# A change to a kernel

A Trainium2 kernel in raw Bass. Each change is traced through the code before it is run; then its result is given, and at the end why.

## The inputs

From the reference program:

~~~python
D_MODEL = 1024
BATCH = 1
SEQ = 256
DEPTH = 1
CHUNK = 64
N_MEM = 256
EPS = 1e-6
SB_HEADS = 8
SB_HEAD_DIM = 64
SB_WIDTH = SB_HEADS * SB_HEAD_DIM
SB_Q_BLOCK = 128
GDN_HEADS = 4
GDN_HEAD_DIM = 128
GDN_WIDTH = GDN_HEADS * GDN_HEAD_DIM
CONV_WIDTH = 4
X_HEADS = 4
X_HEAD_DIM = D_MODEL // X_HEADS
PEER_HEADS = 8
PEER_KEYS = 128
PEER_EXPERTS = PEER_KEYS * PEER_KEYS
PEER_TOPK = 16
PEER_QDIM = 256
PEER_TOKEN_BLOCK = 128
IN_SPLIT_SIZES = (SB_WIDTH, SB_WIDTH, SB_WIDTH, GDN_WIDTH, GDN_WIDTH, GDN_WIDTH, GDN_WIDTH,
                  GDN_HEADS, GDN_HEADS, D_MODEL, D_MODEL)
IN_COLS = 3 * SB_WIDTH + 4 * GDN_WIDTH + 2 * GDN_HEADS + 2 * D_MODEL
GLA_HEADS = 4
GLA_DK = 128
GLA_DV = 128
GLA_LOWRANK = 16
GLA_TAU = 16.0
GLA_QK = GLA_HEADS * GLA_DK
GLA_V = GLA_HEADS * GLA_DV
SGU_GROUPS = 4
SGU_GROUP_DIM = 128
SGU_BLOCK = 128
SGU_W = SGU_GROUPS * SGU_GROUP_DIM
PEER_DKEY = 256
PEER_NKEYS = 128
PEER_EXPERTS_2 = PEER_NKEYS * PEER_NKEYS
def setup_inputs(seed=0):
    out = dict(first_inputs(seed))
    for name, value in second_inputs(seed + 1).items():
        if name != "x":
            out[name + "_2"] = value
    return out
def setup_inputs(seed=0):
    import zlib
    import numpy as np
    out = dict(_drawn_inputs(seed))
    spreads = {}
    factors = {'g_cross': 3.327,
     'g_mem': 2.79,
     'gla_norm_g_2': 67.424,
     'sgu_ln_g_2': 154.462,
     'sgu_ln_b_2': 156.218,
     'sgu_b_2': 74.261,
     'g_peer': 3.065,
     'norm2_g_2': 21.175}
    for name, (base, spread) in spreads.items():
        noise = np.random.default_rng([zlib.crc32(name.encode()), seed]).standard_normal(out[name].shape)
        drawn = base * np.exp(spread * noise) if base else spread * noise
        out[name] = __import__('jax').numpy.asarray(drawn.astype(out[name].dtype))
    for name, factor in factors.items():
        out[name] = (out[name] * factor).astype(out[name].dtype)
    return out
~~~

## The kernel

This version passes the check below. Parts that the changes do not touch are left out, as marked.

~~~python
from contextlib import ExitStack
import concourse.bass as bass
from concourse import mybir
ALU = mybir.AluOpType
ACT = mybir.ActivationFunctionType
AX = mybir.AxisListType
F32 = mybir.dt.float32
F32R = mybir.dt.float32r
I32 = mybir.dt.int32
U32 = mybir.dt.uint32
P = 128
S = 256
NT = S // P
# ... lines 14 to 46 left out
        self.sem, self.base, self.n = sem, 0, 0
    def up(self, by=1):
        self.n += by
        return by
    def at(self, k):
        return self.base + k
class Core:
# ... lines 54 to 59 left out
        self.ps = ctx.enter_context(nc.psum_tensor("ps", [P, BANKS, BANK], F32))
# ... lines 61 to 119 left out
    def high(self, act, upto):
        while self.high_parts < upto:
# ... lines 122 to 129 left out
            self.nc.scalar.activation(self.part(self.w_hi, m, b), self.raw_part(m, b),
                                      ACT.Copy).then_inc(self.named("weights_high").sem, 1)
# ... lines 132 to 135 left out
            v.wait_ge(self.named("weights_high").sem, self.low_parts + 1)
# ... lines 137 to 142 left out
class Filler:
    def __init__(self, K, src, units, dsts):
        self.K, self.src, self.units, self.dsts = K, src, units, dsts
# ... lines 146 to 150 left out
    def matmuls(self, pe, chunks):
        K = self.K
        ps, mm = K.ps, K.nc.tensor.matmul
        done = K.named("projected")
        for _n in range(min(chunks, CHUNKS * len(self.units) - self.chunk)):
            u, part = divmod(self.chunk, CHUNKS)
            m, (c, quarter) = self.units[u], divmod(part, CHUNKS // 2)
            hi, lo = K.split_weights(m)
# ... lines 159 to 162 left out
            for i in (2 * quarter, 2 * quarter + 1):
                for p, (w, x) in enumerate(((hi, self.src[0]), (hi, self.src[1]), (lo, self.src[0]))):
# ... lines 165 to 169 left out
    def evacuate(self, act, op=ACT.Copy):
# ... lines 171 to 175 left out
def stage_setup(K, A):
    nc = K.nc
    ps = K.ps
# ... lines 179 to 182 left out
    with nc.Block() as block:
# ... lines 184 to 201 left out
        def _(pool):
# ... lines 203 to 211 left out
            fill(K.ident[:, :], 0.0)
            keep(K.ident[:, :], [[-1, P]], 0, 1, ALU.not_equal, 1.0)
# ... lines 214 to 243 left out
        def _(pe):
            pe.wait_ge(const.sem, const.at(1))
            pe.wait_ge(params_in.sem, 16 * 7)
            nc.tensor.transpose(ps[:, 0, 0:K.NPROW], K.prow[0:K.NPROW, :], K.ident[0:K.NPROW, 0:K.NPROW])
            for n in range(4):
                last = nc.tensor.transpose(ps[:, 1, n * P:(n + 1) * P], K.sgu_raw[:, n, :], K.ident[:, :])
            last.then_inc(params_ps.sem, params_ps.up())
        @block.vector
        def _(v):
# ... lines 253 to 256 left out
            for b in range(2):
                r = slice(b * CH, (b + 1) * CH)
                for dst, src in ((K.id64, K.ident), (K.up64, K.upper), (K.low64, K.lower)):
# ... lines 260 to 270 left out
def stage_norm(K, items, sp_extra=None):
    nc = K.nc
    ps = K.ps
    sq_act, sq_vec, std, inv = K.named("mean_square_act"), K.named("mean_square_vec"), K.named("std"), K.named("inv_std")
    normed, t_ps = K.named("normed"), K.named("transposed_psum")
    t_act, t_vec = K.named("transposed_act"), K.named("transposed_vec")
    x_in = K.named("x_in")
    N = len(items)
    jobs = [(n, t, half) for n, it in enumerate(items) if it[2] is not None for t in range(NT) for half in range(2)]
    with ExitStack() as ctx, nc.Block() as block:
# ... lines 281 to 294 left out
        def _(act):
# ... lines 296 to 303 left out
            for j, (n, t, half) in enumerate(jobs):
                act.wait_ge(t_ps.sem, t_ps.at(j + 1))
                nc.scalar.activation(items[n][2][0][:, half * 4:half * 4 + 4, t * P:(t + 1) * P],
                                     ps[:, j, :].rearrange("p (k t) -> p k t", k=4),
                                     ACT.Copy).then_inc(t_act.sem, t_act.up())
        @block.vector
        def _(v):
# ... lines 311 to 326 left out
            for j, (n, t, half) in enumerate(jobs):
                v.wait_ge(t_act.sem, t_act.at(j + 1))
                hi, lo = (x[:, half * 4:half * 4 + 4, t * P:(t + 1) * P] for x in items[n][2])
                nc.vector.tensor_tensor(lo, ps[:, j, :].rearrange("p (k t) -> p k t", k=4), hi.bitcast(F32),
                                        ALU.subtract).then_inc(t_vec.sem, t_vec.up())
        @block.tensor
        def _(pe):
            for j, (n, t, half) in enumerate(jobs):
                pe.wait_ge(normed.sem, normed.at(NT * n + t + 1))
                for k in range(4):
                    last = nc.tensor.transpose(ps[:, j, k * P:(k + 1) * P],
                                               items[n][1][:, t, (half * 4 + k) * P:(half * 4 + k + 1) * P], K.ident[:, :])
# ... lines 339 to 341 left out
def cols_jobs(K, units, src, dst, op, engine, arg=None, scale=1.0):
# ... lines 343 to 354 left out
def rows_jobs(K, units, src, dst, op, engine, scale=1.0):
# ... lines 356 to 361 left out
def stage_project(K, jobs, splits=(), split_waits={}, conv=None, norm_next=False, sigmoid=None):
    nc = K.nc
    ps = K.ps
# ... lines 365 to 382 left out
        K.used_at[job[1]] = done.n + j + 1
    prefetch = min(last_unit + 2, len(K.units))
    with nc.Block() as block:
# ... lines 386 to 394 left out
        def _(pe):
            for j, (kind, n, src, off, m, k, dst, op, e, arg, scale) in enumerate(jobs):
                kt = K.units[n][1]
                hi, lo = K.split_weights(n)
# ... lines 399 to 401 left out
                for c in range(k):
                    for i in range(kt):
# ... lines 404 to 407 left out
                        for p, (w, x) in enumerate(((hi, x_hi), (hi, x_lo), (lo, x_hi))):
# ... lines 409 to 417 left out
        def _(act):
            def operand(upto):
                for s in range(s_hi.n - s_hi.base, len(splits)):
# ... lines 421 to 425 left out
                    nc.scalar.activation(x_hi[:, :, :], src[:, :, :], ACT.Copy).then_inc(s_hi.sem, s_hi.up())
# ... lines 427 to 491 left out
def stage_stick_breaking(K, qT, kT, v_rows, o_pair, fill):
    nc = K.nc
    ps = K.ps
# ... lines 495 to 500 left out
    with ExitStack() as ctx, nc.Block() as block:
# ... lines 502 to 571 left out
        def _(act):
# ... lines 573 to 593 left out
            for g in range(NG):
                act.wait_ge(o_ps.sem, o_ps.at(g + 1))
                ac.activation(o_pair[0][:, 2 * g:2 * g + 2, :], ps[:, 2 * g:2 * g + 2, 0:S], ACT.Copy).then_inc(o_out.sem, o_out.up())
# ... lines 597 to 625 left out
def stage_delta_rule(K, cv, gzT, ba, o_pair, fill, gate, x_rows):
    nc = K.nc
    ps = K.ps
    sg = K.named
    NB = NT * GH
    with ExitStack() as ctx, nc.Block() as block:
# ... lines 632 to 635 left out
        def half(b):
            return slice(b * CH, (b + 1) * CH)
        sq = K.XN.rearrange("p t (h s) -> p (t h) s", s=S)
        osq = K.XN.rearrange("p t (h s) -> p t h s", h=GH)[:, :, :, 0:P]
        kr, vr = sb("kr", [P, NT, GH, P]), sb("vr", [P, NT, GH, P])
        last = fill.units[-1]
# ... lines 642 to 708 left out
        def _(v):
# ... lines 710 to 781 left out
            for n in range(NCH - 1):
                T, b = divmod(n, 2)
                if n:
                    v.wait_ge(ws_ps.sem, ws_ps.at(n))
                    v.wait_ge(sol_out.sem, sol_out.at(T + 1))
                    ve.tensor_tensor(u_[half(b), T, :, :], u_[half(b), T, :, :], bank4(2)[half(b)],
# ... lines 788 to 803 left out
            ve.tensor_tensor(u_[half(1), NT - 1, :, :], u_[half(1), NT - 1, :, :], bank4(2)[half(1)],
# ... lines 805 to 819 left out
        def _(act):
# ... lines 821 to 829 left out
            for T in range(NT):
                act.wait_ge(rows_ps.sem, rows_ps.at(T + 1))
                ac.activation(vr[:, T, :, :], bank4(4 + T), ACT.Copy).then_inc(rows_out.sem, rows_out.up())
# ... lines 833 to 850 left out
            for T in range(NT):
                act.wait_ge(kt_ps.sem, kt_ps.at(T + 1))
                ac.activation(kr[:, T, :, :], bank4(4 + T), ACT.Copy).then_inc(kt_out.sem, kt_out.up())
# ... lines 854 to 858 left out
            for n in range(1, len(LEVELS)):
                for T in range(NT):
# ... lines 861 to 865 left out
                    ac.activation(ZT[:, T, :, :], half4(3 * T), ACT.Copy).then_inc(z_out.sem, z_out.up())
            for T in range(NT):
                act.wait_ge(sol_ps.sem, sol_ps.at(T + 1))
                ac.activation(u_[:, T, :, :], bank4(3 * T), ACT.Copy).then_inc(sol_out.sem, sol_out.up())
            act.wait_ge(w_ps.sem, w_ps.at(1))
            for b in (1, 0):
                ac.activation(wT[:, b, :, :, :], ps[:, 1 + 3 * b, :].rearrange("p (t h c) -> p t h c", t=NT, h=GH),
                              ACT.Copy).then_inc(w_out.sem, w_out.up())
            fill.evacuate(act)
            K.high(act, PARTS * (fill.units[6] + 1))
            for n in range(NCH):
                T, b = divmod(n, 2)
                act.wait_ge(o_ps.sem, o_ps.at(n + 1))
                ac.activation(oT[:, :, n * CH:(n + 1) * CH], half4(3 * (n % 2)), ACT.Copy).then_inc(o_out.sem, o_out.up())
# ... lines 880 to 893 left out
            for T in range(NT):
                tt = slice(T * P, (T + 1) * P)
                act.wait_ge(o_gated.sem, o_gated.at(T + 1))
                ac.activation(o_pair[0][:, :, tt], oT[:, :, tt], ACT.Copy).then_inc(o_high.sem, o_high.up())
# ... lines 898 to 901 left out
        def _(pe):
            mm = nc.tensor.matmul
            tr = nc.tensor.transpose
            for T in range(NT):
                for h in range(GH):
                    last = tr(ps[:, 4 + T, h * P:(h + 1) * P], v_[:, h, T * P:(T + 1) * P], K.ident[:, :])
# ... lines 908 to 926 left out
            for T in range(NT):
                for h in range(GH):
                    for b in range(2):
                        c = (T * GH + h) * CH
                        last = mm(ps[half(b), 0, c:c + CH], gb[half(b), T, h, 0:CH], K.up64[half(b), :], start=True, stop=True)
            last.then_inc(gc_ps.sem, gc_ps.up())
            fill.matmuls(pe, 6)
            for n, (ready, done) in enumerate(((k_n, gram_k), (q_n, gram_q))):
                pe.wait_ge(ready.sem, ready.at(1))
                rhs_ = (k_, q_)[n]
                for T in range(NT):
                    for h in range(GH):
                        for b in range(2):
                            c, s = (T * GH + h) * CH, slice(T * P + b * CH, T * P + (b + 1) * CH)
                            last = mm(ps[half(b), 2 + n, c:c + CH], k_[:, h, s], rhs_[:, h, s], start=True, stop=True)
                last.then_inc(done.sem, done.up())
            for T in range(NT):
                for h in range(GH):
                    last = tr(ps[:, 4 + T, h * P:(h + 1) * P], k_[:, h, T * P:(T + 1) * P], K.ident[:, :])
# ... lines 946 to 949 left out
            for T in range(NT):
                for h in range(GH):
                    for b in range(2):
                        c = (T * GH + h) * CH
                        last = mm(ps[:, b, c:c + CH], gb[half(b), T, h, :], K.up64[half(b), :], start=True, stop=True)
            last.then_inc(gc_all.sem, gc_all.up())
            for T in range(NT):
# ... lines 957 to 960 left out
                for h in range(GH):
                    for b in range(2):
                        last = mm(ps[half(b), 3 * T + 2, h * CH:(h + 1) * CH], Q_[half(b), 0, T, h, :], K.id64[half(b), :],
# ... lines 964 to 968 left out
            for n in range(1, len(LEVELS)):
                for T in range(NT):
# ... lines 971 to 975 left out
                    for h in range(GH):
                        for b in range(2):
                            last = mm(ps[half(b), 3 * T, h * CH:(h + 1) * CH], Q_[half(b), n, T, h, :], XT[half(b), T, h, :],
# ... lines 979 to 981 left out
                for T in range(NT):
# ... lines 983 to 985 left out
                    for h in range(GH):
                        for b in range(2):
                            last = mm(ps[half(b), 3 * T + 2, h * CH:(h + 1) * CH], X_[half(b), T, h, :], ZT[half(b), T, h, :],
                                      start=True, stop=True)
                    last.then_inc(xT_ps.sem, xT_ps.up())
                    if n < len(LEVELS) - 1:
                        if T == 0 and n == 1:
                            pe.wait_ge(kt_out.sem, kt_out.at(NT))
                        for h in range(GH):
                            for b in range(2):
                                last = mm(ps[half(b), 3 * T + 1, h * CH:(h + 1) * CH], ZT[half(b), T, h, :], X_[half(b), T, h, :],
# ... lines 997 to 1002 left out
            for T in range(NT):
                pe.wait_ge(xT_out.sem, xT_out.at(NT * (len(LEVELS) - 1) + T + 1))
                for h in range(GH):
                    for b in range(2):
                        last = mm(ps[half(b), 3 * T, h * P:(h + 1) * P], XT[half(b), T, h, :], vb[half(b), T, h, :],
                                  start=True, stop=True)
                last.then_inc(sol_ps.sem, sol_ps.up())
            for T in range(NT):
                for h in range(GH):
                    for b in range(2):
                        c = (T * GH + h) * CH
                        last = mm(ps[:, 1 + 3 * b, c:c + CH], kbe[half(b), T, h, :], XT[half(b), T, h, :], start=True, stop=True)
            last.then_inc(w_ps.sem, w_ps.up())
            for n in range(NCH):
                T, b = divmod(n, 2)
                pe.wait_ge(sol_out.sem, sol_out.at(T + 1))
                if n:
# ... lines 1020 to 1024 left out
                    for h in range(GH):
                        last = mm(ps[half(b), 2, h * P:(h + 1) * P], wT[:, b, T, h, :], states[:, (n - 1) % 2, h, :],
# ... lines 1027 to 1030 left out
                if n < NCH - 1:
                    for h in range(GH):
                        last = mm(ps[:, 5, h * P:(h + 1) * P], kd[half(b), T, h, :], u_[half(b), T, h, :], start=True, stop=True)
# ... lines 1034 to 1041 left out
                for h in range(GH):
# ... lines 1043 to 1045 left out
                    last = mm(o, u_[half(b), T, h, :], e_up[half(b), T, h, :], start=n == 0, stop=True)
# ... lines 1047 to 1057 left out
def stage_cross_attention(K, qT, kT, v_rows, o_pair):
    nc = K.nc
    ps = K.ps
# ... lines 1061 to 1065 left out
    with ExitStack() as ctx, nc.Block() as block:
# ... lines 1067 to 1071 left out
        def _(pe):
# ... lines 1073 to 1079 left out
            for T in range(NT):
                pe.wait_ge(w_rdy.sem, w_rdy.at(T + 1))
                for m in range(NM // P):
                    for h in range(XH):
                        last = nc.tensor.transpose(ps[:, 4 + 2 * T + m, h * P:(h + 1) * P], pr[:, T, h, m * P:(m + 1) * P],
                                                   K.ident[:, :])
# ... lines 1086 to 1117 left out
        def _(act):
# ... lines 1119 to 1124 left out
            for c in range(KD // 2):
                act.wait_ge(o_ps.sem, o_ps.at(c + 1))
                nc.scalar.activation(o_pair[0][:, 2 * c:2 * c + 2, :], ps[:, c, :].rearrange("p (c s) -> p c s", s=S),
                                     ACT.Copy).then_inc(o_out.sem, o_out.up())
    K.end_stage()
def stage_gla_sgu(K, qT, kr, vr, rT, alT, suT, sv, ya_pair, yb_pair):
    nc = K.nc
    ps = K.ps
# ... lines 1133 to 1138 left out
    with ExitStack() as ctx, nc.Block() as block:
# ... lines 1140 to 1143 left out
        St = sb("S", [P, NCH, GH, P])
# ... lines 1145 to 1147 left out
        yaT, ybT = (K.XN[:, n, :].rearrange("p (h s) -> p h s", h=GH) for n in range(2))
# ... lines 1149 to 1243 left out
        def _(act):
# ... lines 1245 to 1262 left out
            ac.activation(yaT[:, :, :], o, ACT.Copy).then_inc(o_out.sem, o_out.up())
# ... lines 1264 to 1269 left out
            for n, (y, pair) in enumerate(((ybT, yb_pair), (yaT, ya_pair))):
                act.wait_ge(y_made.sem, y_made.at(1 + n))
                ac.activation(pair[0], y[:, :, :], ACT.Copy).then_inc(y_high.sem, y_high.up())
    K.end_stage()
def stage_peer(K, units, wq, sk, nkeys, sk_dma, table_u, table_v, gelu):
    nc = K.nc
    ps = K.ps
# ... lines 1277 to 1281 left out
    nb = -(-nkeys // 4)
    sq_act, sq_vec, std, inv, normed, t_ps, t_act, t_vec = (sg(n) for n in (
        "mean_square_act", "mean_square_vec", "std", "inv_std", "normed", "transposed_psum", "transposed_act", "transposed_vec"))
    sk_ps, sk_out, q_out, s_ps, s_out = (sg("key_" + n) for n in ("psum", "T", "query", "scores", "scores_out"))
# ... lines 1286 to 1288 left out
        K.used_at[m] = done.n + p + 1
# ... lines 1290 to 1297 left out
    with ExitStack() as ctx, nc.Block() as block:
# ... lines 1299 to 1312 left out
        K.raw_query = sb("raw_query", [P, UNIT])
        ub = K.wring.rearrange("p a b -> p (a b)").rearrange("p (r d) -> p r d", d=D)
        vbuf = sb("v", [P, RING, D])
        uj = (sb("uj", [P, D])[:, :], K.XN[:, 0, :])
# ... lines 1317 to 1342 left out
        def _(v):
# ... lines 1344 to 1356 left out
                    after(1)
                    ve.max_index(ti[:, 0, 0:8], tv[:, 0, 0:8], hs[:, 0, :]).then_inc(tk.sem, 1)
                    ve.match_replace(hs2[:, 0, :], tv[:, 0, 0:8], hs[:, 0, :], NEG).then_inc(tk.sem, 1)
                elif part == 1:
                    after(2)
                    ve.max_index(ti[:, 1, 0:8], tv[:, 1, 0:8], hs[:, 1, :]).then_inc(tk.sem, 1)
                    ve.match_replace(hs2[:, 1, :], tv[:, 1, 0:8], hs[:, 1, :], NEG).then_inc(tk.sem, 1)
                    after(4)
                    ve.max(tv[:, 0, 8:16], hs2[:, 0, :]).then_inc(tk.sem, 1)
                    after(6)
                    ve.max(tv[:, 1, 8:16], hs2[:, 1, :]).then_inc(tk.sem, 1)
                elif part == 2:
                    after(7)
                    ve.max_index(ti[:, 0, 8:16], tv[:, 0, 8:16], hs2[:, 0, :]).then_inc(tk.sem, 1)
                    after(8)
                    ve.max_index(ti[:, 1, 8:16], tv[:, 1, 8:16], hs2[:, 1, :]).then_inc(tk.sem, 1)
                    ve.tensor_tensor(cand[:, :, :], tv[:, 0, :].unsqueeze(2).to_broadcast([P, TOPK, TOPK]),
                                     tv[:, 1, :].unsqueeze(1).to_broadcast([P, TOPK, TOPK]), ALU.add).then_inc(tk.sem, 1)
                elif part == 3:
                    after(11)
                    ve.max(bv[:, 0:8], c1).then_inc(tk.sem, 1)
                    ve.tensor_copy(tf[:, :, :], ti[:, :, :]).then_inc(tk.sem, 1)
                    after(12)
                    ve.max_index(bp[:, 0:8], bv[:, 0:8], c1).then_inc(tk.sem, 1)
                    ve.match_replace(c2, bv[:, 0:8], c1, NEG).then_inc(tk.sem, 1)
                elif part == 4:
                    after(15)
                    ve.max(bv[:, 8:16], c2).then_inc(tk.sem, 1)
                    after(16)
                    ve.max_index(bp[:, 8:16], bv[:, 8:16], c2).then_inc(tk.sem, 1)
                    if g >= SHIFTS:
                        v.wait_ge(g_exp.sem, g_exp.at(g - SHIFTS + 1))
                    ve.tensor_scalar(shifted[:, g % SHIFTS, :], bv[:, :], bv[:, 0:1], None, ALU.subtract).then_inc(tk.sem, 1)
                elif part == 5:
                    after(17)
                    ve.tensor_scalar(pp[:, 0, :], bp[:, :], 4, None, ALU.logical_shift_right).then_inc(tk.sem, 1)
                    ve.tensor_scalar(pp[:, 1, :], bp[:, :], TOPK - 1, None, ALU.bitwise_and).then_inc(tk.sem, 1)
                    after(20)
                    ve.tensor_copy(pf[:, :, :], pp[:, :, :]).then_inc(tk.sem, 1)
                elif part == 6:
                    after(21)
                    for a in range(2):
                        ve.tensor_tensor(eq[:, a, :, :], pf[:, a, :].unsqueeze(2).to_broadcast([P, TOPK, TOPK]),
                                         K.iota16[:, :].unsqueeze(1).to_broadcast([P, TOPK, TOPK]), ALU.is_equal).then_inc(tk.sem, 1)
                    for a in range(2):
                        after(22 + a)
                        ve.tensor_tensor(eq[:, a, :, :], eq[:, a, :, :], tf[:, a, :].unsqueeze(1).to_broadcast([P, TOPK, TOPK]),
                                         ALU.mult).then_inc(tk.sem, 1)
                else:
                    after(25)
                    ve.tensor_reduce(sel[:, :, :], eq[:, :, :, :], AX.X, ALU.add).then_inc(tk.sem, 1)
                    after(26)
                    ve.scalar_tensor_tensor(out=sel[:, 0, :], in0=sel[:, 0, :], scalar=float(NK), in1=sel[:, 1, :],
                                            op0=ALU.mult, op1=ALU.add).then_inc(tk.sem, 1)
                    after(27)
                    ve.tensor_copy(idx[:, T, h * TOPK:(h + 1) * TOPK], sel[:, 0, :]).then_inc(picked.sem, 1)
            def weigh(g):
                v.wait_ge(g_exp.sem, g_exp.at(g + 1))
                ve.reciprocal(ginv[:, g % 2:g % 2 + 1], gsum[:, g % 2:g % 2 + 1]).then_inc(g_inv.sem, 1)
                if g >= 2:
                    v.wait_ge(dia.sem, dia.at(TOPK * (g - 1)))
                v.wait_ge(g_inv.sem, g_inv.at(g + 1))
                v.wait_ge(act_r.sem, act_r.at(g + 1))
                ve.scalar_tensor_tensor(out=weight[:, g % 2, :], in0=active[:, g % 2, :], scalar=ginv[:, g % 2:g % 2 + 1],
                                        in1=gate[:, g % 2, :], op0=ALU.mult, op1=ALU.mult).then_inc(wts.sem, 1)
            def add_tokens(T):
                v.wait_ge(pe_used.sem, pe_used.at(on_tensor(PER_T * (T + 1))))
                ve.tensor_tensor(K.X[:, T, :], K.X[:, T, :], ps[:, 2 * T:2 * T + 2, :].rearrange("p b c -> p (b c)"),
                                 ALU.add).then_inc(out_r.sem, 1)
            for T in range(1, NT):
                ve.scalar_tensor_tensor(out=K.XN[:, T, :], in0=K.X[:, T, :], scalar=1.0 / D, in1=K.X[:, T, :], op0=ALU.mult,
                                        op1=ALU.mult, accum_out=ss[:, T:T + 1]).then_inc(sq_vec.sem, sq_vec.up())
            v.wait_ge(std.sem, std.at(1))
            ve.reciprocal(iv[:, :], sd[:, :]).then_inc(inv.sem, inv.up())
            v.wait_ge(sg(f"gain_in{gain_slot}").sem, 16 * gain_load)
            v.wait_ge(inv.sem, inv.at(1))
            for T in range(NT):
                ve.scalar_tensor_tensor(out=K.XN[:, T, :], in0=K.X[:, T, :], scalar=iv[:, T:T + 1], in1=K.gain[:, gain_slot, :],
                                        op0=ALU.mult, op1=ALU.mult).then_inc(normed.sem, normed.up())
            for j in range(2 * NT):
                T, half = divmod(j, 2)
                v.wait_ge(t_act.sem, t_act.at(j + 1))
                hi, lo = (x[:, half * 4:half * 4 + 4, T * P:(T + 1) * P] for x in K.XNT)
                ve.tensor_tensor(lo, ps[:, j, :].rearrange("p (k t) -> p k t", k=4), hi.bitcast(F32),
                                 ALU.subtract).then_inc(t_vec.sem, t_vec.up())
            K.low(v, PARTS * (n0 + 2))
            for part in range(TK_PARTS):
                top_k(0, part)
            for g in range(HEADS):
                for s in range(TOPK):
                    i = g * TOPK + s
                    v.wait_ge(u_in[i % RING].sem, u_in[i % RING].at(16 * (i // RING + 1)))
                    if i >= 2:
                        v.wait_ge(u_used.sem, u_used.at(i - 1))
                    if i % PER_T == 0:
                        v.wait_ge(x_ps.sem, x_ps.at(g // PH + 1))
                    ve.scalar_tensor_tensor(out=uj[i % 2], in0=ub[:, i % RING, :], scalar=1.0, in1=tokens(g // PH),
                                            op0=ALU.mult, op1=ALU.mult, accum_out=hidden[:, g % 2, s:s + 1]).then_inc(u_used.sem, 1)
                    if s == 0:
                        if g:
                            weigh(g - 1)
                    elif g == 0:
                        if s <= TK_PARTS:
                            top_k(1, s - 1)
                        if s >= TK_PARTS:
                            top_k(2, s - TK_PARTS)
                    elif g + 2 < HEADS and 1 <= s <= TK_PARTS:
                        top_k(g + 2, s - 1)
                    elif g == PH + 2 and s == TOPK - 2:
                        add_tokens(0)
                    if i in LOW_AT:
                        K.low(v, PARTS * (n0 + 3 + LOW_AT.index(i)))
            weigh(HEADS - 1)
            v.wait_ge(wts.sem, wts.at(HEADS))
            for n, s in enumerate(LAST_VEC):
                j = FIRST_LAST + s
                v_arrived(v, j)
                if n:
                    v.wait_ge(vec_used.sem, vec_used.at(n))
                ve.scalar_tensor_tensor(out=K.X[:, NT - 1, :], in0=vbuf[:, j % RING, :], scalar=weight[:, (HEADS - 1) % 2, s:s + 1],
                                        in1=K.X[:, NT - 1, :], op0=ALU.mult, op1=ALU.add).then_inc(vec_used.sem, 1)
            v.wait_ge(vec_used.sem, vec_used.at(len(LAST_VEC)))
            add_tokens(NT - 1)
        @block.scalar
        def _(act):
            def high(p):
                K.high(act, PARTS * (n0 + p + 1))
            def query(p):
                act.wait_ge(done.sem, done.at(p + 1))
                if p >= 2:
                    act.wait_ge(s_ps.sem, s_ps.at(p - 1))
                nc.scalar.activation(qT[:, p % 2, :, :], ps[:, 6 + p % 2, :].rearrange("p (c t) -> p c t", c=2),
                                     ACT.Copy).then_inc(q_out.sem, 1)
            def scored(p):
                act.wait_ge(s_ps.sem, s_ps.at(p + 1))
                nc.scalar.activation(scores[:, :, 2 * p * NK:2 * (p + 1) * NK], ps[:, 2 + p % 2, :].rearrange("p (t c) -> p t c", t=NT),
                                     ACT.Copy).then_inc(s_out.sem, 1)
            def gate_exp(g):
                act.wait_ge(tk.sem, tk.at(TK_STEPS * g + TK_SHIFTED))
                nc.scalar.activation(gate[:, g % 2, :], shifted[:, g % SHIFTS, :], ACT.Exp,
                                     accum_out=gsum[:, g % 2:g % 2 + 1]).then_inc(g_exp.sem, 1)
                nc.scalar.activation(K.unread[:, :], K.ones[:, 0:1], gelu).then_inc(ready.sem, 1)
            def tokens_out(T):
                nc.scalar.activation(tokens(T), K.XN[:, T, :], ACT.Copy).then_inc(x_ps.sem, 1)
            nc.scalar.activation(K.XN[:, 0, :], K.X[:, 0, :], ACT.Square, scale=float(D) ** -0.5,
                                 accum_out=ss[:, 0:1]).then_inc(sq_act.sem, sq_act.up())
            act.wait_ge(sq_act.sem, sq_act.at(1))
            act.wait_ge(sq_vec.sem, sq_vec.at(NT - 1))
            nc.scalar.activation(sd[:, :], ss[:, :], ACT.Sqrt, bias=K.eps[:, 0:1]).then_inc(std.sem, std.up())
            high(0)
            for j in range(2 * NT):
                T, half = divmod(j, 2)
                act.wait_ge(t_ps.sem, t_ps.at(j + 1))
                nc.scalar.activation(K.XNT[0][:, half * 4:half * 4 + 4, T * P:(T + 1) * P],
                                     ps[:, j, :].rearrange("p (k t) -> p k t", k=4), ACT.Copy).then_inc(t_act.sem, t_act.up())
            high(1)
            for b in range(nb):
                k = min(4, nkeys - 4 * b)
                act.wait_ge(sk_ps.sem, sk_ps.at(1))
                nc.scalar.activation(sk[:, 4 * b:4 * b + k, :], ps[:, 4 + b, 0:k * P].rearrange("p (k n) -> p k n", k=k),
                                     ACT.Copy).then_inc(sk_out.sem, sk_out.up())
            act.wait_ge(sk_out.sem, sk_out.at(nb))
            tokens_out(0)
            query(0)
            scored(0)
            high(2)
            query(1)
            scored(1)
            gate_exp(0)
            high(3)
            query(2)
            scored(2)
            high(4)
            query(3)
            scored(3)
            high(5)
            query(4)
            scored(4)
            for g in range(HEADS):
                act.wait_ge(u_used.sem, u_used.at(TOPK * (g + 1)))
                nc.scalar.activation(active[:, g % 2, :], hidden[:, g % 2, :], gelu).then_inc(act_r.sem, 1)
                act.wait_ge(wts.sem, wts.at(g + 1))
                for s in range(TOPK):
                    j = g * TOPK + s
                    if on_vector(j):
                        continue
                    n = on_tensor(j)
                    if n >= DIAGS:
                        act.wait_ge(pe_used.sem, pe_used.at(n - DIAGS + 1))
                    nc.scalar.activation(diag[:, n % DIAGS, :], K.ident[:, :], ACT.Copy,
                                         scale=weight[:, g % 2, s:s + 1]).then_inc(dia.sem, 1)
                if g + 1 < HEADS:
                    gate_exp(g + 1)
                if 5 + g < PH:
                    if 6 + g < PH:
                        high(6 + g)
                    query(5 + g)
                    scored(5 + g)
                elif 5 + g == PH:
                    act.wait_ge(q_out.sem, q_out.at(PH))
                    tokens_out(1)
            K.sqrt_table()
        @block.gpsimd
        def _(pool):
            def gather_u(i):
                g, s = divmod(i, TOPK)
                if s == 0:
                    pool.wait_ge(picked.sem, picked.at(g + 1))
                if i == 0:
                    pool.wait_ge(p_lo.sem, PARTS * (n0 + 2))
                if i >= RING:
                    pool.wait_ge(u_used.sem, u_used.at(i - RING + 1))
                nc.gpsimd.indirect_dma_start(ub[:, i % RING, :], None, table_u, bass.IndirectOffsetOnAxis(
                    ap=idx[:, g // PH, i % PER_T:i % PER_T + 1], axis=0)).then_inc(u_in[i % RING].sem, 16)
            def gather_v(j):
                if j >= RING:
                    if on_vector(j - RING):
                        pool.wait_ge(vec_used.sem, vec_used.at(LAST_VEC.index(j - RING - FIRST_LAST) + 1))
                    else:
                        pool.wait_ge(pe_used.sem, pe_used.at(on_tensor(j - RING) + 1))
                nc.gpsimd.indirect_dma_start(vbuf[:, j % RING, :], None, table_v, bass.IndirectOffsetOnAxis(
                    ap=idx[:, j // PER_T, j % PER_T:j % PER_T + 1], axis=0)).then_inc(v_in[j % RING].sem, 16)
            for i in range(RING):
                gather_u(i)
            for j in range(RING):
                gather_v(j)
            for i in range(RING, RING + LAG):
                gather_u(i)
            for i in range(RING + LAG, ROWS):
                gather_u(i)
                gather_v(i - LAG)
            for j in range(ROWS - LAG, ROWS):
                gather_v(j)
        @block.tensor
        def _(pe):
            mm = nc.tensor.matmul
            def query(p):
                hi, lo = K.split_weights(n0 + p)
                pe.wait_ge(p_hi.sem, PARTS * (n0 + p + 1))
                if p >= 2:
                    pe.wait_ge(q_out.sem, q_out.at(p - 1))
                for c in range(2):
                    for i in range(KD):
                        for m, x in enumerate(K.XNT):
                            mm(ps[:, 6 + p % 2, c * S:(c + 1) * S], hi[:, i, c * P:(c + 1) * P], x[:, i, :],
                               start=c == 0 and i == 0 and m == 0, stop=False, skip_group_check=True)
                pe.wait_ge(p_lo.sem, PARTS * (n0 + p + 1))
                for c in range(2):
                    for i in range(KD):
                        last = mm(ps[:, 6 + p % 2, c * S:(c + 1) * S], lo[:, i, c * P:(c + 1) * P], K.XNT[0][:, i, :],
                                  start=False, stop=i == KD - 1, skip_group_check=True)
                last.then_inc(done.sem, 1)
            def score(p):
                pe.wait_ge(q_out.sem, q_out.at(p + 1))
                if p >= 2:
                    pe.wait_ge(s_out.sem, s_out.at(p - 1))
                for T in range(NT):
                    for c in range(2):
                        at = (T * 2 + c) * NK
                        last = mm(ps[:, 2 + p % 2, at:at + NK], qT[:, p % 2, c, T * P:(T + 1) * P], sk[:, (2 * p + c) % nkeys, :],
                                  start=True, stop=True)
                last.then_inc(s_ps.sem, 1)
            pe.wait_ge(sk_dma.sem, sk_dma.at(0))
            for n in range(nkeys):
                last = nc.tensor.transpose(ps[:, 4 + n // 4, (n % 4) * P:(n % 4 + 1) * P], sk[:, n, :], K.ident[:, :])
            last.then_inc(sk_ps.sem, sk_ps.up())
            for j in range(2 * NT):
                T, half = divmod(j, 2)
                pe.wait_ge(normed.sem, normed.at(T + 1))
                for k in range(4):
                    last = nc.tensor.transpose(ps[:, j, k * P:(k + 1) * P], K.XN[:, T, (half * 4 + k) * P:(half * 4 + k + 1) * P],
# ... lines 1628 to 1636 stand in the diff
                if 5 + g < PH and s == TOPK // 2:
                    query(5 + g)
                if 5 + g < PH and s == TOPK // 2 + 2:
                    score(5 + g)
                if on_vector(j):
                    continue
                T, n = j // PER_T, on_tensor(j)
                pe.wait_ge(dia.sem, dia.at(n + 1))
                v_arrived(pe, j)
                if j == PER_T:
                    pe.wait_ge(s_out.sem, s_out.at(PH))
                ends = j == PER_T - 1 or n == ROWS - len(LAST_VEC) - 1
                for c in range(2):
                    last = mm(ps[:, 2 * T + c, :], diag[:, n % DIAGS, :], vbuf[:, j % RING, c * BANK:(c + 1) * BANK],
                              start=j % PER_T == 0, stop=ends)
                last.then_inc(pe_used.sem, 1)
        for sig, by in ((tk, TK_STEPS * HEADS), (picked, HEADS), (u_used, ROWS), (pe_used, ROWS - len(LAST_VEC)),
                        (vec_used, len(LAST_VEC)), (dia, ROWS - len(LAST_VEC)), (out_r, NT), (x_ps, NT), (g_exp, HEADS), (g_inv, HEADS),
                        (act_r, HEADS), (wts, HEADS), (ready, HEADS), (p_in, 16 * (PH - 2)),
                        (done, PH), (q_out, PH), (s_ps, PH), (s_out, PH)):
            sig.up(by)
        for sig in u_in + v_in:
            sig.up(16 * ROWS // RING)
    K.gains_used += 1
    K.end_stage()
def stage_store(K, out):
    nc = K.nc
    stored = K.named("stored")
    with nc.Block() as block:
        @block.sync
        def _(sp):
            sp.dma_start(out.rearrange("(t p) d -> p t d", p=P), K.XN[:, :, :]).then_inc(stored.sem, stored.up(16))
            sp.wait_ge(stored.sem, stored.at(16))
    K.end_stage()
def program(nc, A, out):
    with ExitStack() as root:
        K = Core(nc, root)
        sb = K.sb
        K.X = sb("X", [P, NT, D])
        K.XN = sb("XN", [P, NT, D])
        K.XNT = (sb("XNT_high", [P, KD, S], F32R), sb("XNT_low", [P, KD, S], F32R))
        K.wring = sb("wring", [P, RAW, UNIT])
        K.w_hi, K.w_lo = sb("w_hi", [P, SPLIT, UNIT], F32R), sb("w_lo", [P, SPLIT, UNIT], F32R)
        K.gain = sb("gain", [P, GAIN_SLOTS, D])
        K.ident, K.ones, K.neg_ones, K.neg_tri, K.upper, K.lower, K.same = (
            sb(name, [P, P]) for name in ("ident", "ones", "neg_ones", "neg_tri", "upper", "lower", "same"))
        K.in_chunk = sb("in_chunk", [P, 2, P])
        K.id64, K.up64, K.low64 = (sb(name, [P, CH]) for name in ("id64", "up64", "low64"))
        K.level64 = sb("level64", [P, len(LEVELS), CH])
        K.eps, K.unread = sb("eps", [P, 1]), sb("unread", [P, 1])
        K.iota16i, K.iota16 = sb("iota16i", [P, TOPK], I32), sb("iota16", [P, TOPK])
        K.NPROW = TAPS * 3 * GH + 1 + GH
        K.prow, K.pcol = sb("prow", [64, P]), sb("pcol", [P, 64])
        K.gdn_gain = K.pcol[:, TAPS * 3 * GH:TAPS * 3 * GH + 1]
        K.gla_gain = K.pcol[:, TAPS * 3 * GH + 1:K.NPROW]
        K.wgu = sb("wgu", [LOWRANK, GW])
        K.a_log, K.a_exp, K.dt_bias = sb("a_log", [P, GH]), sb("a_exp", [P, GH]), sb("dt_bias", [P, GH])
        K.sgu_wT = sb("sgu_wT", [P, GH, P])
        K.gains = [A[n] for n in ("g_mix", "g_cross", "g_mem", "g_peer", "g_final", "norm1_g", "norm2_g", "final_g")]
        W1, W2 = A["w_in"], A["w_in_2"]
        gates1 = 3 * SB_W + 4 * GW + 2 * GH
        gates2 = 4 * GW + LOWRANK + 2 * GW
        add = K.add_units
        u_conv, u_sb, u_gz, u_ba = add(W1, 3 * SB_W, 3 * GW), add(W1, 0, 3 * SB_W), add(W1, 3 * SB_W + 3 * GW, GW), add(W1, 3 * SB_W + 4 * GW, 2 * GH)
        u_gate1 = add(W1, gates1, 2 * D)
        u_up1 = add(A["w_sb_up"], 0, D, BANK), add(A["w_gdn_up"], 0, D, BANK)
        u_mix = add(A["w_mix_out"], 0, D)
        u_cq, u_ckv, u_co = add(A["w_cq"], 0, D), add(A["w_ckv"], 0, 2 * D), add(A["w_co"], 0, D)
        u_pq1 = add(A["w_pq"], 0, 2 * D, ring=2)
        u_q2, u_k2, u_v2, u_r2 = (add(W2, n * GW, GW) for n in range(4))
        u_al, u_su, u_sv = add(W2, 4 * GW, P, P), add(W2, 4 * GW + LOWRANK, GW), add(W2, 5 * GW + LOWRANK, GW)
        u_gate2 = add(W2, gates2, 2 * D)
        u_up2 = add(A["w_branch_a"], 0, D, BANK), add(A["w_branch_b"], 0, D, BANK)
        u_out2 = add(A["w_out"], 0, D)
        u_pq2 = add(A["peer_wq"], 0, 2 * D, ring=2)
        K.query_ends = [u_pq1[2], u_pq2[2]]
        K.load_limit = K.next_limit(0)
        with ExitStack() as c:
            K.sgu_raw = sb("sgu_raw", [P, GH, P], ctx=c)
            K.level = sb("level", [P, len(LEVELS), P], ctx=c)
            stage_setup(K, A)
        stage_norm(K, [(K.X, K.XN, K.XNT)])
# ... lines 1719 to 1730 left out
        with ExitStack() as c:
# ... lines 1732 to 1734 left out
            with ExitStack() as c2:
# ... lines 1736 to 1738 left out
                with ExitStack() as c3:
                    sq_, sk_ = (K.XN[:, T, :].rearrange("p (c s) -> p c s", s=S) for T in range(NT))
                    sv_ = sb("sb_v", [P, 4, S], ctx=c3)
                    sv_r = sv_[:, :, :].rearrange("p a b -> p (a b)").rearrange("p (t n) -> p t n", t=NT)
                    with ExitStack() as c4:
# ... lines 1744 to 1746 left out
                        jobs += cols_jobs(K, u_sb[0:2], K.XNT, sq_, ACT.Copy, "A", scale=float(SB_DIM) ** -0.5)
                        jobs += cols_jobs(K, u_sb[2:4], K.XNT, sk_, ACT.Copy, "A")
                        jobs += rows_jobs(K, u_sb[4:6], K.XNT, sv_r, ACT.Copy, "A")
# ... lines 1750 to 1757 left out
        with ExitStack() as c:
# ... lines 1759 to 1761 left out
            with ExitStack() as c2:
# ... lines 1763 to 1769 left out
                with ExitStack() as c3:
                    memT = split_pair("memT", KD, c3)
                    with ExitStack() as c4:
                        mem = sb("mem", [P, NT, D], ctx=c4)
                        stage_norm(K, [(K.X, K.XN, K.XNT), (mem, memN, memT)], loads)
                    jobs = cols_jobs(K, u_cq, K.XNT, qT, ACT.Copy, "A")
                    jobs += cols_jobs(K, u_ckv[0:4], memT, kT, ACT.Copy, "A")
# ... lines 1777 to 1782 left out
            stage_norm(K, [(K.X, K.XN, None)])
            K.X, K.XN = K.XN, K.X
            first_keys.close()
            with ExitStack() as c2:
# ... lines 1787 to 1791 left out
                stage_norm(K, [(K.X, K.XN, K.XNT)], second_rows)
# ... lines 1793 to 1811 left out
        stage_norm(K, [(K.X, K.XN, None)])
# ... lines 1813 to 1840 left out
~~~

## The check

Each version is built for the chip and then run in the instruction-level simulator with its race detector on. The run must end, and the outputs must be finite and agree with the reference within bounds. A version can fail by a data race, a semaphore race, a deadlock, NaN or inf, wrong values, a read of memory that it has not written, or a refusal by the build. The simulator fills memory that was never written with NaN and refuses most reads of bytes that still belong to an earlier tile.

## Change 1, to the kernel above

~~~diff
--- before.py
+++ after.py
@@ -1628,9 +1628,10 @@
                                                K.ident[:, :])
                 last.then_inc(t_ps.sem, t_ps.up())
             pe.wait_ge(t_vec.sem, t_vec.at(2 * NT))
-            pe.wait_ge(sk_out.sem, sk_out.at(nb))
             for p in range(5):
                 query(p)
+                if p == 0:
+                    pe.wait_ge(sk_out.sem, sk_out.at(nb))
                 score(p)
             for j in range(ROWS):
                 g, s = divmod(j, TOPK)
~~~

### Trace

1. The single hunk sits in `stage_peer`, in the TensorE block. It removes `pe.wait_ge(sk_out.sem, sk_out.at(nb))` from before the `for p in range(5)` loop and puts it inside the loop, under `if p == 0:`, between `query(0)` and `score(0)`. It touches semaphore `sk_out`, the PSUM banks of `query(0)`, and `sk`. No shape, operand or increment changes.

2. Does `score(0)` still see finished keys? `score(p)` reads `sk[:, (2 * p + c) % nkeys, :]`, which ScalarE writes with `.then_inc(sk_out.sem, sk_out.up())`. The moved wait for `nb` increments stands before `score(0)`, and later scores follow on the same queue. The SBUF side of `sk` is closed by `pe.wait_ge(sk_out.sem, sk_out.at(nb))` in its new place.

3. Could the move cause a deadlock? ScalarE reaches the key copies after `high(0)`, four `t_act` copies and `high(1)`, and each copy waits only on `sk_ps.at(1)`. TensorE gives that increment before its `normed` transposes. The ScalarE `query(0)`, which waits for `done.at(1)`, comes after `act.wait_ge(sk_out.sem, sk_out.at(nb))`. The key copies never need `query(0)` from TensorE, so no circle forms.

4. Which banks do the key transposes use? They write `ps[:, 4 + n // 4, (n % 4) * P:(n % 4 + 1) * P]`. For n=0 that is bank 4, columns 0:128; for n=8 it is bank 6, columns 0:128; for n=15 it is bank 7, columns 384:512. ScalarE reads them back by `ps[:, 4 + b, 0:k * P]`: b=0 bank 4, b=1 bank 5, b=2 bank 6, b=3 bank 7.

5. Which banks does `query` use? It writes `ps[:, 6 + p % 2, c * S:(c + 1) * S]`: p=0 is bank 6, columns 0:256 and 256:512. p=1 is bank 7, but it now comes after the moved wait, so only p=0 is exposed. The overlap on bank 6 exists if `nkeys` is above 8.

6. How large is `nkeys`? The calls are in left-out lines. The inputs give `PEER_HEADS = 8` and `PEER_QDIM = 256`, and `w_pq` has 2·D = 2048 columns, so 8 query units of two 128-wide halves. The index `(2 * p + c) % nkeys` runs 0 to 15. Separate keys per head and half give 16, while the modulo serves a smaller set shared between heads. The `nb` loop over several banks also fits a call with 16, where `nb` = 4. This remains an inference, but a strong one. With a shared set of 2, `nb` = 1 and only bank 4 is used, which would not collide.

7. Does anything else order the ScalarE read of bank 6 before `query(0)`? TensorE waits on `t_vec.at(4)`, then `p_hi.sem` at `PARTS * (n0 + 1)`. `t_vec` 4 follows VectorE's fourth subtraction, which follows `t_act` 4. On ScalarE, the four `t_act` copies and `high(0)` precede `high(1)` and the key copies. So both TensorE waits can be met before the b=0 copy even starts. The earlier `normed` waits concern work still farther back.

8. Does the low half help? `pe.wait_ge(p_lo.sem, PARTS * (n0 + p + 1))` comes only after the 32 high-weight matmuls have been issued. The first of those carries `start=c == 0 and i == 0 and m == 0`, so at c=0, i=0, m=0 it overwrites bank 6, columns 0:256, which hold keys 8 and 9. Columns 256:512, keys 10 and 11, have their written bits cleared and are overwritten at c=1.

9. What follows on ScalarE? The copy for b=2 waits only on `sk_ps.at(1)`, met long ago, and reads `ps[:, 6, 0:512]` while or after TensorE writes it. The PSUM page of the Trainium skill says that a TensorE write and a ScalarE read of one bank and quadrant together raise a collision and are not arbitrated. Nothing orders the pair in either direction. In effect `sk[:, 8:12, :]` can receive partial query sums, which would also spoil the scores of heads 4 and 5.

10. Other neighbours: `query(0)` reads `K.XNT`, closed by `t_vec.at(4)`. The scores write banks 2 and 3, whose `t_ps` contents were consumed before `t_vec` 4. Those are sound.

11. Weighing: the fault met first is the unordered pair on bank 6 between TensorE's `query(0)` writes and ScalarE's key copy b=2. The wrong values come after it as a consequence. The removed position of the `sk_out` wait was the only printed ordering for that pair. The forecast is a data race, with the unseen `nkeys` as the remaining doubt.

Verdict before the run: it fails with a data race (chance of passing: 5 in 100).

### Result

The version failed with a data race.

~~~text
PsumBankConflict: PSUM bank conflict (core 0): PE WRITE(ps) and the earlier Activation READ(ps) both use PSUM bank 6, partitions 0-31, and nothing orders them: the earlier instruction is Activation instruction #232 and engine PE is only synchronized with Activation instructions through #227.
Prior Instruction I-6399 : ACT Activation wait:S[key_psum]>=1 out=[dt.float32@sk1_set+1024:[[2048, 128], [1, 512]]] in=[dt.float32@ps_set+3072:[[4096, 128], [1, 512]], 0, 1, 0] func=ActivationFunctionType.Copy  update:S[key_T]++1
Current Instruction I-9145 :  PE Matmult wait:S[weights_high]>=96 out=[dt.float32@ps_set+3072:[[4096, 128], [1, 256]]] in=[dt.float32r@XNT_high_set:[[2048, 128], [1, 256]], dt.float32r@w_hi_set+2048:[[4096, 128], [1, 128]]] start_tensor_calc=True stop_tensor_calc=False tile_size=(128, 128) tile_position=(0, 0) 
~~~

## Trying a fix

Steps 5, 7 and 9 found this: the prior `key_psum` instruction is copy b=2 (ps+3072 is bank 6, sk1+1024 is key 8), and the current matmul is the first of `query(0)`. A repair can order only that copy before it, as the third `sk_out` increment does.

~~~diff
--- before.py
+++ after.py
@@ -1629,4 +1629,6 @@
                 last.then_inc(t_ps.sem, t_ps.up())
             pe.wait_ge(t_vec.sem, t_vec.at(2 * NT))
+            if nb > 2:
+                pe.wait_ge(sk_out.sem, sk_out.at(3))
             for p in range(5):
                 query(p)
~~~

ScalarE copies banks 4, 5 and 6 in order, so count 3 frees bank 6 before `query(0)`; bank 7 and the key reads stay behind the full wait. With `nb` of 1 or 2, bank 6 holds no keys. The fourth increment follows the counted three on ScalarE, and no key copy needs `query(0)`, so neither a semaphore race nor a deadlock is expected. Left-out lines leave a small doubt. Chance of passing: 94 in 100.

The patched version passed the check.

The run confirms that the build and simulator accept the order; the patched version was not run on a chip. The patch cures the fault. With 16 keys it gives up the overlap of `query(0)` with copies b=0 to b=2 and keeps that with b=3, since on TensorE the wait for `nb` stands only before `score(0)`. The pass does not show how many keys the other call has. No other printed place needs mending.

## Why change 1 failed

The rule is in the message and on the PSUM page of the Trainium skill: two engines on one bank and quadrant must be ordered, a TensorE write after a ScalarE read included. Before the change, `pe.wait_ge(sk_out.sem, sk_out.at(nb))` ahead of `query(0)` supplied that order. A chip would be harmed when the two overlap, by a collision error and wrong data; without overlap, matmul output could still replace unread keys.

The trace in hindsight. Steps 7 to 9 decided it: the waits left before `query(0)` do not cover the b=2 copy. Their recount holds: 2 · 8 · 2 = 32 high-weight matmuls, keys 8 to 11 in bank 6, and p = 4 and 5 as their users. Step 6 inferred `nkeys` from the inputs and the indexing, since the calls are left out; the message's sk row of 2048 elements, at 128 per key, settles it at 16 for this set. The wrong values of step 9 were not shown by a run: the check stopped at the unordered pair, which the patched version orders.

To carry over. When a wait is moved past a block of matmuls, list the PSUM banks that the awaited reads use as well as the SBUF result, and compare them with the banks which the overtaking matmuls write.
